# A change to a kernel

A Trainium2 kernel in Tile. Each change is traced through the code before it is run; then its result is given, and at the end why.

## The inputs

From the reference program:

~~~python
D_MODEL = 1024
BATCH = 1
SEQ = 1024
DEPTH = 1
DEC_BATCH = 8
DEC_SEQ = 1
PAST_LEN = 8192
PAGE_SIZE = 128
N_HEADS = 8
HEAD_K = D_MODEL // N_HEADS
HEAD_V = D_MODEL // N_HEADS
D_HGRN = N_HEADS * HEAD_K
D_CONV = D_MODEL
CONV_W = 3
N_META = 16
CHUNK = 32
EPS = 1e-6
SPLIT_WIDTHS = (D_HGRN, D_HGRN, N_HEADS * HEAD_V, N_HEADS * HEAD_V,
                D_CONV, D_CONV, D_CONV, D_CONV, D_MODEL, D_MODEL)
D_IN = sum(SPLIT_WIDTHS)
kernel_name = "hgrn2_shortconv_gated_hybrid_step"
_drawn_inputs = setup_inputs
def setup_inputs(seed: int = 0) -> dict:
    key = jax.random.key(seed)
    ks = jax.random.split(key, 16)
    f32 = jnp.float32
    nrm = lambda k, s, sc: jax.random.normal(k, s, f32) * sc
    return {
        "x_prompt": nrm(ks[0], (BATCH, SEQ, D_MODEL), 1.0),
        "x_sample": nrm(ks[1], (DEC_BATCH, DEC_SEQ, D_MODEL), 1.0),
        "state_hgrn": nrm(ks[2], (DEPTH, DEC_BATCH, N_HEADS, HEAD_K, HEAD_V), 0.5),
        "state_conv": nrm(ks[3], (DEPTH, DEC_BATCH, CONV_W - 1, D_CONV), 0.5),
        "meta_tokens": nrm(ks[4], (N_META, D_MODEL), 1.0),
        "w_in": nrm(ks[5], (DEPTH, D_MODEL, D_IN), D_MODEL ** -0.5),
        "norm_pre": 1.0 + nrm(ks[6], (DEPTH, D_MODEL), 0.02),
        "norm_post": 1.0 + nrm(ks[7], (DEPTH, D_MODEL), 0.02),
        "lb_logits": nrm(ks[8], (DEPTH + 1, D_HGRN), 0.5),
        "hgrn_norm": 1.0 + nrm(ks[9], (DEPTH, HEAD_V), 0.02),
        "conv_w": nrm(ks[10], (DEPTH, CONV_W, D_CONV), CONV_W ** -0.5),
        "w_a": nrm(ks[11], (DEPTH, N_HEADS * HEAD_V, D_MODEL), (N_HEADS * HEAD_V) ** -0.5),
        "w_b": nrm(ks[12], (DEPTH, D_CONV, D_MODEL), D_CONV ** -0.5),
        "w_o": nrm(ks[13], (DEPTH, D_MODEL, D_MODEL), D_MODEL ** -0.5),
    }
def setup_inputs(seed=0):
    import zlib
    import numpy as np
    out = dict(_drawn_inputs(seed))
    spreads = {}
    factors = {'norm_post': 11.742, 'hgrn_norm': 12.387}
    for name, (base, spread) in spreads.items():
        noise = np.random.default_rng([zlib.crc32(name.encode()), seed]).standard_normal(out[name].shape)
        drawn = base * np.exp(spread * noise) if base else spread * noise
        out[name] = __import__('jax').numpy.asarray(drawn.astype(out[name].dtype))
    for name, factor in factors.items():
        out[name] = (out[name] * factor).astype(out[name].dtype)
    return out
~~~

## The kernel

This version passes the check below. Parts that the changes do not touch are left out, as marked.

~~~python
from contextlib import ExitStack
import concourse.bass as bass
import concourse.tile as tile
from concourse import mybir
from concourse.masks import make_identity
from concourse._compat import with_exitstack
F32 = mybir.dt.float32
F32R = mybir.dt.float32r
I32 = mybir.dt.int32
U8 = mybir.dt.uint8
AF = mybir.ActivationFunctionType
ALU = mybir.AluOpType
EPS = 1e-6
HL = 524
# ... lines 15 to 17 left out
def cap(t, off, dims):
    a = t[:]
    return bass.AP(a.tensor, a.offset + off, ap=[list(a.ap[0])] + [list(d) for d in dims])
@with_exitstack
def hybrid_step(ctx: ExitStack, tc: tile.TileContext,
# ... lines 23 to 26 left out
    vec, act, pool, pe, sync = nc.vector, nc.scalar, nc.gpsimd, nc.tensor, nc.sync
    const = ctx.enter_context(tc.tile_pool(name="const", bufs=1))
# ... lines 29 to 31 left out
    psh = ctx.enter_context(tc.tile_pool(name="psh", bufs=4, space=bass.MemoryType.PSUM))
    xp = x_prompt[0]
    xs = x_sample.rearrange("b s d -> (b s) d")
    def abank():
        return psg.tile([128, 512], F32, name="ga", tag="ga")
    def bbank():
        return psg.tile([128, 512], F32, name="gb", tag="gb")
    def hbank():
        return psh.tile([128, 512], F32, name="h", tag="h")
    BUFS = {"x": 2, "zs": 2, "w": 3, "wq": 5, "sm": 2, "cs": 2, "sc": 2, "st": 5}
    def slot(tag, n=NX, dt=F32):
        return sb.tile([128, n], dt, name=tag, tag=tag, bufs=BUFS.get(tag, 1))
    ident = const.tile([128, 128], F32, name="ident")
    make_identity(nc, ident)
    ones_r = const.tile([128, 128], F32R, name="ones_r")
    ones = ones_r[:, 0:128].bitcast(F32)
    one_ = slot("sm", 512)
    pool.memset(one_[:, 0:128], 1.0)
    act.copy(ones_r, one_[:, 0:128])
    half = const.tile([128, 8], F32, name="half")
    pool.memset(half, -0.5)
# ... lines 53 to 68 stand in the diff
        pool.tensor_tensor(out=out, in0=out, in1=half[0:rows, 0:n], op=ALU.pow)
    def small(n):
        return slot("st", n)
    def split(src, hi, lo, eng=None):
        act.copy(hi, src)
        (eng or vec).tensor_tensor(out=lo, in0=src, in1=hi.bitcast(F32), op=ALU.subtract)
    def load_quarter(src, kk):
        raw = slot("wq", HL)[:, 0:512]
        sync.dma_start(raw.rearrange("p (k c) -> p k c", k=4),
                       src[512 * kk:512 * kk + 512].rearrange("(k p) c -> p k c", p=128))
        return raw
    def weight(src, hi="w", lo="w", eng=None, places=None):
        raws = [load_quarter(src, kk) for kk in range(2)]
        hi, lo = places or (slot(hi, 1024, F32R), slot(lo, 1024, F32R))
        for kk in range(2):
            split(raws[kk], hi[:, 512 * kk:512 * kk + 512], lo[:, 512 * kk:512 * kk + 512], eng)
        return hi, lo
    def sec_of(sec, m):
        c0 = 1024 * sec + 128 * m
        return w_in[0][:, c0:c0 + 128]
    def mm3(pt, wh, wl, xh, xl, first, last, onto=False):
        pe.matmul(pt, wh, xh, start=first, stop=False, skip_group_check=onto)
        pe.matmul(pt, wh, xl, start=False, stop=False, skip_group_check=onto)
        pe.matmul(pt, wl, xh, start=False, stop=last, skip_group_check=onto)
    def factor(j):
        return slot(f"s{j}h", 4 * HL, F32R), slot(f"s{j}l", 4 * HL, F32R)
    def at(b, k):
        return tuple(p[:, HL * k:HL * k + HL] for p in b)
    def whole(h, l, out):
        pool.tensor_tensor(out=out, in0=h.bitcast(F32), in1=l.bitcast(F32), op=ALU.add)
# ... lines 99 to 101 left out
    def weave(main, n_main, side, weights):
        total, due, k = float(sum(weights)), 0.0, 0
        for i in range(n_main):
            next(main, None)
            while k < len(weights) and due + 0.5 * weights[k] <= (i + 1) * total / n_main:
                due += weights[k]
                k += 1
                next(side, None)
        drain(side)
# ... lines 111 to 116 stand in the diff
    rows_of = const.tile([128, 4], I32, name="rows_of")
    pool.iota(rows_of, pattern=[[256, 4]], base=255, channel_multiplier=-1)
    wpre, scratch = slot("x", 1024), slot("zs", 1024)
    def load_chunk(c):
        xt = norm[c] = slot(NT[c], 1024)
        if c % 2:
            pool.indirect_dma_start(xt[:, 0:1024], None, xp,
# ... lines 124 to 173 stand in the diff
    def small_parts(src, to):
        here = [[HL, 4], [1, 12]]
        split(src.rearrange("p (k c) -> p k c", k=4), cap(to[0], 512, here), cap(to[1], 512, here))
    def comp(t, base, blocks, b, B):
        return cap(t, base, [[2 * B, blocks], [b, 2], [1, B]])
    tiles = [{} for _ in range(8)]
    vd = [kept.tile([8, 128], F32, name=f"vd{m}", tag=f"vd{m}") for m in range(8)]
    later = []
    def flush():
        todo, later[:] = later[:], []
        for f in todo:
            f()
    def of_head(m, t, h, c0, n):
        if t not in tiles[m]:
            tiles[m][t] = slot(t)
        return tiles[m][t][:, HL * h + c0:HL * h + c0 + n]
    def added(pt, s, out=None):
        if s is None:
            return pt
        out = s if out is None else out
        vec.tensor_tensor(out=out, in0=pt, in1=s, op=ALU.add)
        return out
    def sigmoid(y, n, out=None):
        sg = slot("cs", HL - 256)[:, 0:n] if out is None else out
        act.activation(out=sg, in_=y, func=AF.Sigmoid)
        return sg
    def i_out(m, h, c0, n, pt, s):
        out = of_head(m, "it", h, c0, n)
        if s is None:
            act.copy(out, pt)
        else:
            added(pt, s, out)
    def f_out(m, h, c0, n, pt, s):
        out = of_head(m, "f", h, c0, n)
        sigmoid(added(pt, s, out), n, out)
        act.activation(out=out, in_=out, func=AF.Identity, scale=omlb[:, m:m + 1], bias=lb[:, m:m + 1])
    def q_out(m, h, c0, n, pt, s):
        out = of_head(m, "x", h, c0, n)
        y = added(pt, s)
        sg = sigmoid(y, n)
        later.append(lambda: (vec if s is None else pool).tensor_tensor(out=out, in0=y, in1=sg, op=ALU.mult))
    def z_out(m, h, c0, n, pt, s):
        out = of_head(m, "zs", h, c0, n)
        y = added(pt, s)
        sg = sigmoid(y, n)
        later.append(lambda: vec.scalar_tensor_tensor(out=out, in0=y, scalar=hnorm, in1=sg, op0=ALU.mult, op1=ALU.mult))
    W_HG = [0.8, 1.7, 1.7, 1.8, 1.4, 1.2, 1.9, 3.3] + [3.2] * 5 + [2.2] + [0.8, 0.8, 0.8, 1.9, 1.9, 1.2, 1.2, 1.2, 1.2]
    def hgrn(m):
# ... lines 222 to 229 stand in the diff
            for j in range(4):
                c0 = HL * g + 128 * j
                pe.transpose(pt[:, 128 * j:128 * j + 128], src[:, c0:c0 + 128], ident)
            act.copy(to[:, 512 * g:512 * g + 512], pt)
        turned(iT, V, 0)
        yield
        both = [[HL, 2], [1, 512]]
        kms = slot("u", 1024)
        vec.tensor_tensor(out=cap(kms, 0, [[512, 2], [1, 512]]), in0=cap(K, 0, both), in1=cap(X, 0, both), op=ALU.mult)
        turned(iT, V, 1)
        yield
        dh, dl = slot("kt", 1024, F32R), slot("s", 1024, F32R)
        act.copy(dh[:, 0:1024], kms[:, 0:1024])
        vec.tensor_tensor(out=cap(X, 0, both), in0=cap(X, 0, both), in1=cap(F, 0, both), op=ALU.mult)
        ex = slot("ex", 24)
        pool.tensor_copy(cap(ex, 0, [[12, 2], [1, 12]]), cap(iT, 512, [[HL, 2], [1, 12]]))
        yield
        vec.tensor_tensor(out=dl[:, 0:1024], in0=kms[:, 0:1024], in1=dh[:, 0:1024].bitcast(F32), op=ALU.subtract)
        pt = hbank()
        pe.transpose(pt[0:24, 0:128], ex, ident)
        vms = slot("vms", 128)
# ... lines 251 to 256 stand in the diff
        parts = slot("ee", 1024, F32R)
        ph, pl = parts[:, 0:512], parts[:, 512:1024]
        act.copy(ph, kms[:, 0:512])
        yield
        vec.tensor_tensor(out=pl, in0=kms[:, 0:512], in1=ph.bitcast(F32), op=ALU.subtract)
        A = slot("a", 1024)
        pts = [hbank(), hbank()]
        for g, pt in enumerate(pts):
            pe.matmul(pt, ones_r, dh[:, 512 * g:512 * g + 512], start=True, stop=False)
            pe.matmul(pt, ones_r, dl[:, 512 * g:512 * g + 512], start=False, stop=True)
        yield
        for g, pt in enumerate(pts):
            vec.tensor_tensor(out=cap(A, 512 * g, [[128, 4], [1, 128]]), in0=cap(pt, 0, [[128, 4], [1, 128]]),
                              in1=cap(ident, 0, [[0, 4], [1, 128]]), op=ALU.mult)
        got = hbank()
        pe.matmul(got, ones_r, ph, start=True, stop=False)
        pe.matmul(got, ones_r, pl, start=False, stop=True)
        yield
        def meta_keys():
            em = slot("em", 16)
            pool.tensor_tensor(out=cap(K, 517, [[HL, 2], [2, 4]]), in0=cap(K, 517, [[HL, 2], [2, 4]]),
# ... lines 278 to 288 left out
        ee = slot("ee", 1024)
        kmt, S0 = ee[0:24, 0:128], ee[:, 128:256]
        ke = slot("ke", 24)
        def place_scores(l, pt):
            B = 1 << l
# ... lines 294 to 300 left out
            for r in range(128 // B):
                ps, cols = slice(B * r, B * r + B), [[128, 4], [1, B]]
                off, base = B * (r - r % 2), (512 if r % 2 else B)
                part = lambda t, o: bass.AP(t.tensor, t.offset + o, ap=[list(t.ap[0])] + cols)
                act.copy(part(A[ps], base + off), part(pt[ps], B * r))
        eb, eo = F, 0
        for l in range(7):
            B = 1 << l
# ... lines 309 to 370 left out
        def read_half(g):
# ... lines 372 to 379 left out
            ms = small(4)
            for j in range(4):
                act.activation(out=onb[:, 512 * g + 128 * j:512 * g + 128 * j + 128],
                               in_=pt[:, 128 * j:128 * j + 128], func=AF.Square,
                               scale=128.0 ** -0.5, accum_out=ms[:, j:j + 1])
            rs = small(4)
# ... lines 386 to 399 left out
        yield
        chain(0, p0)
        p1 = new_states(1)
        yield
        chain(1, p1)
        r0 = read_half(0)
        yield
# ... lines 407 to 409 left out
        yield
        scaled(1, *r1)
        b0 = back(0)
        yield
        gated(0, b0)
        b1 = back(1)
        yield
        gated(1, b1)
# ... lines 418 to 539 stand in the diff
        def add(p):
            if p < len(pairs):
                a11, a21, a22 = raws[p, 0, 0], raws[p, 1, 0], raws[p, 1, 1]
                s2, s3 = sums[p] = [slot("sm", 512)[:, 0:512] for _ in range(2)]
                pool.tensor_tensor(out=s3, in0=a11, in1=a21, op=ALU.subtract)
                pool.tensor_tensor(out=a21, in0=a21, in1=a22, op=ALU.add)
                pool.tensor_tensor(out=s2, in0=a21, in1=a11, op=ALU.subtract)
        def source(i):
            p, j = divmod(i, 7)
            s2, s3 = sums.get(p, (None, None))
            if j == 6:
                return s2
            return (raws[p, 0, 0], raws[p, 0, 1], s2, raws[p, 1, 0], s3, raws[p, 1, 1])[j] if j != 2 else s2
        def high(i):
            if i < 7 * len(pairs):
                w = ops[i] = slot("w", 1024, F32R)
                act.copy(w[:, 0:512], source(i))
        def low(i):
            p, j = divmod(i, 7)
            if i < 7 * len(pairs):
                w = ops[i]
                (pool if j in pairs[p][2] else vec).tensor_tensor(
                    out=w[:, 512:1024], in0=source(i), in1=w[:, 0:512].bitcast(F32), op=ALU.subtract)
                if j == 2:
                    s2 = sums[p][0]
                    pool.tensor_tensor(out=s2, in0=raws[p, 0, 1], in1=s2, op=ALU.subtract)
        for r, kk in ((0, 0), (0, 1), (1, 0), (1, 1)):
            load(0, r, kk)
        for i in range(2):
# ... lines 569 to 574 stand in the diff
            held = {}
            for j in range(7):
                i = 7 * p + j
                if j == 0:
                    load(p + 1, 0, 0)
                    load(p + 1, 0, 1)
                if j in (1, 2):
                    load(p + 1, 1, j - 1)
                if j == 3:
                    pc = [bbank(), bbank()]
                w = ops.pop(i)
                dst = (pa, pb, pa, pc, pa, pa, pc)[j] if j > 2 else (pa, pb, pa)[j]
                onto = j in (2, 4, 5, 6)
                if j in (0, 2, 4):
                    held[j] = slot("sc", HL)
                for c, ((c0, n), pt) in enumerate(zip(chunks, dst)):
                    o = pt[:, 0:n]
                    for k in range(4):
                        xh, xl = at(factors[j], k)
                        mm3(o, w[:, 128 * k:128 * k + 128], w[:, 512 + 128 * k:640 + 128 * k],
                            xh[:, c0:c0 + n], xl[:, c0:c0 + n], k == 0 and not onto, k == 3, onto)
                    flush()
# ... lines 597 to 614 stand in the diff
        while later:
            flush()
    def head_pairs(m):
        def pair(secs, outs, n):
            return (tuple(sec_of(x, m) for x in secs), chunks_of(n), () if m else (1, 3, 5),
                    lambda r, h, c0, w, pt, s: outs[r](m, h, c0, w, pt, s), lambda: None)
        return [pair((2, 1), (i_out, f_out), HL), pair((0, 3), (q_out, z_out), HY)]
    NEW = 128
    conv = {}
    def u_pair(m):
        got = []
        def u_out(h, c0, n, a):
            C, U = got
            b = C[:, HL * h + c0:HL * h + c0 + n]
            eng = pool if h else vec
            j = c0 // 128
            cols = lambda v, o, dims: bass.AP(v.tensor, v.offset + o, ap=[list(v.ap[0])] + dims)
            eng.tensor_tensor(out=cap(U, (520 if h else 2) + 130 * j, [[130, 2], [1, 128]]),
                              in0=cols(a, 0, [[128, 2], [1, 128]]), in1=cols(b, 0, [[128, 2], [1, 128]]), op=ALU.mult)
            if n > 256:
                eng.tensor_tensor(out=U[:, 1040 + 6 * h:1046 + 6 * h], in0=a[:, 256:262], in1=b[:, 256:262], op=ALU.mult)
        def evac(r, h, c0, n, pt, s):
            if not got:
                got.extend((slot("it"), slot("x", 1052)))
            C = got[0]
            if r == h:
                vec.tensor_tensor(out=C[:, HL * h + c0:HL * h + c0 + n], in0=pt, in1=s, op=ALU.add)
            elif s is None:
                u_out(h, c0, n, pt)
            else:
                vec.tensor_tensor(out=s, in0=pt, in1=s, op=ALU.add)
                u_out(h, c0, n, s)
        def end():
            U = got[1]
            smp = [[6, 2], [1, 4]]
            pool.tensor_copy(U[:, 0:2], cap(U, 1045, [[-1, 2]]))
            pool.tensor_copy(cap(U, 130, [[130, 3], [1, 2]]), cap(U, 521, [[130, 3], [-1, 2]]))
            pool.tensor_copy(cap(U, 648, [[130, 4], [1, 2]]), cap(U, 129, [[130, 4], [-1, 2]]))
            pool.tensor_copy(cap(cx, NEW + 18 * m, [[1, 2]]), cap(U, 911, [[-1, 2]]))
            pool.tensor_copy(cap(cx, NEW + 18 * m + 2, [[2, 8]]), cap(cx, 16 * m + 1, [[2, 8]]))
            pool.tensor_copy(cap(cx, NEW + 18 * m + 3, [[8, 2], [2, 4]]), cap(U, 1040, smp))
            T = conv[m] = slot("zs", NY)
            def taps(h):
                d4 = [[130, 4], [1, 128]]
                o4 = cap(T, HY * h, [[128, 4], [1, 128]])
                sh = (520 + 2, 520 + 1, 520) if h else (0, 1, 2)
                act.activation(out=o4, in_=cap(U, sh[0], d4), func=AF.Copy, scale=tap(0, m))
                for j in (1, 2):
                    vec.scalar_tensor_tensor(out=o4, in0=cap(U, sh[j], d4), scalar=tap(j, m), in1=o4,
                                             op0=ALU.mult, op1=ALU.add)
            def sample_taps():
                ts = cap(T, 512, [[HY, 2], [1, 4]])
                past = lambda r: cap(cx, 16 * m + r, [[8, 2], [2, 4]])
                vec.tensor_scalar(out=ts, in0=past(0), scalar1=tap(0, m), scalar2=None, op0=ALU.mult)
                vec.scalar_tensor_tensor(out=ts, in0=past(1), scalar=tap(1, m), in1=ts, op0=ALU.mult, op1=ALU.add)
                vec.scalar_tensor_tensor(out=ts, in0=cap(U, 1040, smp), scalar=tap(2, m), in1=ts,
                                         op0=ALU.mult, op1=ALU.add)
            later.append(lambda: (taps(0), later.append(lambda: (taps(1), sample_taps()))))
        return (sec_of(5, m), sec_of(6, m)), chunks_of(518), (), evac, end
    def b_pair(m):
        def evac(r, h, c0, n, pt, s):
# ... lines 676 to 687 stand in the diff
                lambda: sync.dma_start(ob_d[m], conv[m][:, 0:NY]))))
        return (sec_of(4, m), sec_of(7, m)), chunks_of(HY), (), evac, end
    def gate_pair(sec, m, dst):
        def evac(r, h, c0, n, pt, s):
            out = slot("cs", HL - 256)[:, 0:n] if s is None else s
            sigmoid(added(pt, s), n, out)
            sync.dma_start(dst[m + r][:, HY * h + c0:HY * h + c0 + n], out)
        return (sec_of(sec, m), sec_of(sec, m + 1)), chunks_of(HY), (), evac, lambda: None
    def context_out():
        for g in range(2):
            pt = hbank()
            for j in range(4):
                c = NEW + 18 * (4 * g + j)
                pe.transpose(pt[0:18, 128 * j:128 * j + 128], cx[:, c:c + 18], ident)
            nct = slot("sm", 512)
# ... lines 703 to 750 stand in the diff
    def one(*tags, dt=F32R):
        return [place(t, 1, dt)[0] for t in tags]
    RAWS = ("it", "u", "v", "a", "ee")
    def fill(src, parts, ks, places):
        raws = {}
        for k in ks:
            raws[k] = slot(RAWS[k % 5], NY)
            sync.dma_start(raws[k], src[k])
            if src is oz_d:
                pool.tensor_copy(cap(raws[k], 512, [[HY, 2], [1, 4]]), cap(smpz, 8 * k, [[4, 2], [1, 4]]))
        his, los = places
        for k, hi, lo in zip(ks, his, los):
            split(raws[k][:, 0:NY], hi, lo)
            parts[k] = hi, lo
    def in_factor(j):
        return place(f"s{j}h", 2), place(f"s{j}l", 2)
    pa, pb = {}, {}
    tail = {j: lambda ks=ks, f=f: fill(oz_d, pa, ks, in_factor(f))
            for j, ks, f in ((0, (0, 1), 0), (1, (2, 3), 1), (2, (4, 5), 2), (3, (6, 7), 3))}
    gates = [gate_pair(8, m, ga_d) for m in (0, 2, 4, 6)] + [gate_pair(9, m, gb_d) for m in (0, 2, 4, 6)]
# ... lines 771 to 788 stand in the diff
        banks = [b() for b in ((hbank,) * 4 if y_gemm.n % 2 else (abank, abank, bbank, bbank))]
        y_gemm.n += 1
        for k in range(8):
            ks = slice(128 * k, 128 * k + 128)
            xh, xl = parts[k]
            for (h, c0, n), pt in zip(CH_Y, banks):
                o = HY * h + c0
                mm3(pt[:, 0:n], wh[:, ks], wl[:, ks], xh[:, o:o + n], xl[:, o:o + n], k == 0, k == 7)
        for (h, c0, n), pt in zip(CH_Y, banks):
            evac(slice(HY * h + c0, HY * h + c0 + n), pt[:, 0:n])
# ... lines 799 to 803 left out
    def w_y(w, m):
        return weight(w[0][:, 128 * m:128 * m + 128], lo=("f", "s")[m % 2])
# ... lines 806 to 864 left out
    def residual(rows, y, ms, xt, dst):
        rs = small(1)
        vec.tensor_scalar(out=rs[0:rows], in0=ms[0:rows, 0:1], scalar1=ms[0:rows, 1:2], scalar2=EPS,
                          op0=ALU.add, op1=ALU.add)
# ... lines 869 to 878 left out
        vec.tensor_tensor(out=y[0:rows, hs], in0=src, in1=wpost[0:rows, hs], op=ALU.mult)
    def token_in(t):
        xt = [slot("wq", 512)[:, 0:512] for h in range(2)]
# ... lines 882 to 884 left out
    def out_step(t, h, k, pt):
        ts, hs = slice(128 * t, 128 * t + 128), slice(512 * h, 512 * h + 512)
        gh, gl = gp[k]
        wh, wl = wo[k]
        mm3(pt, gh[:, ts], gl[:, ts], wh[:, hs], wl[:, hs], k == 0, k == 7)
    banks = {(t, h): (abank, bbank, hbank, hbank)[t]() for t in range(4) for h in range(2)}
    for k in range(8):
        for (t, h), pt in banks.items():
            out_step(t, h, k, pt)
    for t in range(4):
        xt, y, ms = token_in(t), slot(("w", "x")[t % 2], 1024), small(2)
# ... lines 896 to 898 left out
    xt, y, yl, ms = slot("f", 1024), slot("w", 1024), slot("s", 1024), small(2)
    sync.dma_start(xt[0:8, 0:1024], xs)
    xt = [xt[:, 512 * h:512 * h + 512] for h in range(2)]
    for h in range(2):
        hs = slice(512 * h, 512 * h + 512)
        pt = abank()
# ... lines 905 to 910 left out
        vec.tensor_tensor(out=y[0:8, hs], in0=y[0:8, hs], in1=yl[0:8, hs], op=ALU.add)
        half_out(8, y[0:8, hs], y, ms, h)
    residual(8, y, ms, xt, y_sample.rearrange("b s d -> (b s) d"))
    for t in range(4, 8):
        xt, y, ms = token_in(t), slot(("w", "x")[t % 2], 1024), small(2)
# ... lines 916 to 925 left out
def kernel(**inputs):
# ... lines 927 to 931 left out
    for name in _INS:
        a = _np.ascontiguousarray(inputs[name])
        arrays[f"in_{name}_dram"] = a
        args.append(nc.dram_tensor(f"in_{name}_dram", a.shape, mybir.dt.from_np(a.dtype), kind="ExternalInput").ap())
    for i, (shape, dtype) in enumerate(_OUTS):
        dt = mybir.dt.from_np(_np.dtype(dtype))
        args.append(nc.dram_tensor(f"out_{i}_dram", shape, dt, kind="ExternalOutput").ap())
# ... lines 939 to 942 left out
~~~

## The check

Each version is built for the chip and then run in the instruction-level simulator with its race detector on. The run must end, and the outputs must be finite and agree with the reference within bounds. A version can fail by a data race, a semaphore race, a deadlock, NaN or inf, wrong values, a read of memory that it has not written, or a refusal by the build. The simulator fills memory that was never written with NaN and refuses most reads of bytes that still belong to an earlier tile. Tile gives a tile its slot at its first write; tiles of one tag take their slots in the order in which the code first writes them, while other ready work may be reordered; a deadlock over slots is found when the kernel is built. The race detector takes semaphore waits and drains, with what follows from them, as order. Queue order serves between TensorE's matmuls and transposes, except in the row-tile case below; on another engine it does not order a compute instruction's write after an earlier compute instruction's read, whatever the distance. It also counts as data races, when nothing orders them, two engines on one PSUM bank and 32-partition quadrant, reads included; two matmuls from different row tiles of one tiling mode into one bank and quadrant; and two Pool instructions in which different Q7 cores both read or both write the same 16 partitions, the cores being counted from each operand's start partition. A wait on an engine's compute instruction covers its earlier compute instructions. Most reads of SBUF or PSUM bytes last written under another tensor's name are refused, padding included.

## Change 1, to the kernel above

~~~diff
--- before.py
+++ after.py
@@ -53,16 +53,6 @@
     smpv = const.tile([128, 8, 4, 8], F32, name="smpv")
     smpz = const.tile([128, 64], F32, name="smpz")
     cx = const.tile([128, 272], F32, name="cx")
-    masks = const.tile([128, 5, 4, 128], U8, name="masks")
-    pi, fi = slot("sc", 128, I32), slot("sc", 128, I32)
-    pool.iota(pi[:, 0:128], pattern=[[0, 128]], base=0, channel_multiplier=1)
-    pool.iota(fi[:, 0:128], pattern=[[1, 128]], base=0, channel_multiplier=0)
-    for l in range(5):
-        if l:
-            for t in (pi, fi):
-                vec.tensor_scalar(out=t[:, 0:128], in0=t[:, 0:128], scalar1=1, scalar2=None, op0=ALU.logical_shift_right)
-        vec.tensor_tensor(out=masks[:, l], in0=cap(pi, 0, [[0, 4], [1, 128]]), in1=cap(fi, 0, [[0, 4], [1, 128]]),
-                          op=ALU.is_equal)
     def rsqrt(out, ms):
         rows, n = ms.shape[0], ms.shape[1]
         pool.tensor_scalar(out=out, in0=ms, scalar1=EPS, scalar2=None, op0=ALU.add)
@@ -111,6 +101,8 @@
     def chunks_of(n):
         return (0, 256), (256, n - 256)
     CH_Y = tuple((h, c0, n) for h in range(2) for c0, n in chunks_of(HY))
+    ordered = ExitStack()
+    ordered.enter_context(tc.manual_schedule())
     b11, b21, t2, b12, t3, t4, b22 = (factor(j) for j in range(7))
     NT = ("u", "a", "s", "ee", "kt", "v", "x", "zs")
     norm = {}
@@ -124,50 +116,62 @@
                                     bass.IndirectOffsetOnAxis(ap=rows_of[:, c // 2:c // 2 + 1], axis=0))
         else:
             sync.dma_start(xt[:, 0:1024], xp[128 * c:128 * c + 128, :])
-    def normalise(rows, xt):
-        ms = small(1)
-        act.activation(out=scratch[0:rows], in_=xt[0:rows, 0:1024], func=AF.Square, scale=1.0 / 32.0,
+    scale = {}
+    def square(c, rows=128):
+        ms, rs = small(1), small(1)
+        act.activation(out=scratch[0:rows], in_=norm[c][0:rows, 0:1024], func=AF.Square, scale=1.0 / 32.0,
                        accum_out=ms[0:rows])
-        rs = small(1)
         rsqrt(rs[0:rows], ms[0:rows])
-        vec.scalar_tensor_tensor(out=xt[0:rows, 0:1024], in0=xt[0:rows, 0:1024], scalar=rs[0:rows, 0:1],
-                                 in1=wpre[0:rows], op0=ALU.mult, op1=ALU.mult)
-    def turn(xt, kk, to, c0):
-        pt = hbank()
+        scale[c] = rs
+    def normalise(c, rows=128):
+        xt = norm[c][0:rows, 0:1024]
+        vec.scalar_tensor_tensor(out=xt, in0=xt, scalar=scale[c][0:rows, 0:1], in1=wpre[0:rows],
+                                 op0=ALU.mult, op1=ALU.mult)
+    turned_ = {}
+    def turn(c, kk):
+        pt = turned_[c, kk] = hbank()
         for k in range(4):
-            pe.transpose(pt[:, 128 * k:128 * k + 128], xt[:, 512 * kk + 128 * k:512 * kk + 128 * k + 128], ident)
+            pe.transpose(pt[:, 128 * k:128 * k + 128], norm[c][:, 512 * kk + 128 * k:512 * kk + 128 * k + 128], ident)
+    def turn_high(c, kk, to):
         here = [[HL, 4], [1, 128]]
-        split(cap(pt, 0, [[128, 4], [1, 128]]), cap(to[0], c0, here), cap(to[1], c0, here))
-    def prep_chunk(c):
-        xt = norm[c]
-        normalise(128, xt)
+        act.copy(cap(to[0], 128 * (c // 2), here), cap(turned_[c, kk], 0, [[128, 4], [1, 128]]))
+    def turn_low(c, kk, to):
+        here = [[HL, 4], [1, 128]]
+        vec.tensor_tensor(out=cap(to[1], 128 * (c // 2), here), in0=cap(turned_.pop((c, kk)), 0, [[128, 4], [1, 128]]),
+                          in1=cap(to[0], 128 * (c // 2), here).bitcast(F32), op=ALU.subtract)
+    def turns(c):
         for kk in range(2):
-            turn(xt, kk, ((b11, b12), (b21, b22))[kk][c % 2], 128 * (c // 2))
+            turn(c, kk)
+    def highs(c):
+        for kk in range(2):
+            turn_high(c, kk, ((b11, b12), (b21, b22))[kk][c % 2])
+    def lows(c):
+        for kk in range(2):
+            turn_low(c, kk, ((b11, b12), (b21, b22))[kk][c % 2])
     def block(c, kk):
         return norm[c][:, 512 * kk:512 * kk + 512]
     def less(out, a, b, eng):
         eng.tensor_tensor(out=out, in0=a, in1=b, op=ALU.subtract)
-    def sums12(i, e1=None, e2=None):
+    def sums12(i):
         c = 2 * i
-        less(block(c + 1, 0), block(c + 1, 0), block(c, 0), e1 or pool)
-        less(block(c + 1, 1), block(c + 1, 1), block(c + 1, 0), e2 or vec)
-    def sums34(i, e1=None, e2=None):
+        less(block(c + 1, 0), block(c + 1, 0), block(c, 0), vec)
+        less(block(c + 1, 1), block(c + 1, 1), block(c + 1, 0), vec)
+    def sums34(i):
         c = 2 * i
-        less(block(c, 0), block(c + 1, 1), block(c, 0), e1 or pool)
-        less(block(c, 1), block(c, 1), block(c + 1, 1), e2 or pool)
+        less(block(c, 0), block(c + 1, 1), block(c, 0), pool)
+        less(block(c, 1), block(c, 1), block(c + 1, 1), pool)
     def load_small():
-        xt = slot("k", 1024)
+        xt = norm["s"] = slot("k", 1024)
         sync.dma_start(xt[0:16, 0:1024], meta_tokens)
         sync.dma_start(xt[16:24, 0:1024], xs)
-        return xt
-    def prep_small(xt):
-        normalise(24, xt)
-        B = slot("sm", 192)
+    def turn_small():
+        pts = [hbank(), hbank()]
         for kk in range(2):
-            pt = hbank()
             for k in range(4):
                 c0 = 512 * kk + 128 * k
-                pe.transpose(pt[:, 24 * k:24 * k + 24], xt[0:24, c0:c0 + 128], ident[0:24, 0:24])
+                pe.transpose(pts[kk][:, 24 * k:24 * k + 24], norm["s"][0:24, c0:c0 + 128], ident[0:24, 0:24])
+        B = slot("cs", 192)
+        for kk, pt in enumerate(pts):
             act.copy(cap(B, 96 * kk, [[12, 4], [48, 2], [1, 4]]), cap(pt, 16, [[24, 4], [4, 2], [1, 4]]))
             act.copy(cap(B, 96 * kk + 4, [[12, 4], [48, 2], [1, 8]]), cap(pt, 15, [[24, 4], [-8, 2], [-1, 8]]))
         return [B[:, 48 * i:48 * i + 48] for i in range(4)]
@@ -222,8 +226,6 @@
         X, F, iT, ZS = (tiles[m][t] for t in ("x", "f", "it", "zs"))
         K = slot("k")
         act.activation(out=K, in_=F, func=AF.Copy, scale=-1.0, bias=1.0)
-        for i, t in enumerate((F, X, ZS)):
-            pool.tensor_copy(cap(smpv, 32 * m + 8 * i, [[4, 2], [1, 4]]), cap(t, 512, [[HL, 2], [1, 4]]))
         V = slot("v", 1024)
         def turned(src, to, g):
             pt = hbank()
@@ -251,6 +253,8 @@
         act.copy(vms[0:24], pt[0:24, 0:128])
         sync.dma_start(vd[m][0:4], vms[0:4])
         sync.dma_start(vd[m][4:8], vms[12:16])
+        for i, t in enumerate((F, X, ZS)):
+            pool.tensor_copy(cap(smpv, 32 * m + 8 * i, [[4, 2], [1, 4]]), cap(t, 512, [[HL, 2], [1, 4]]))
         yield
         vec.tensor_tensor(out=comp(kms, 0, 256, 1, 1), in0=comp(K, 0, 256, HL + 1, 1), in1=comp(X, 1, 256, HL - 1, 1),
                           op=ALU.mult)
@@ -418,122 +422,25 @@
         for h in range(2):
             sync.dma_start(oz_d[m][:, HY * h:HY * h + HY], ZS[:, HL * h:HL * h + HY])
         yield
-    load_chunk(0)
-    sync.dma_start(wpre, norm_pre.broadcast_to([128, 1024]))
-    load_chunk(2)
-    pv = slot("sm", 512)
-    sync.dma_start(pv[0:16, 0:128], lb_logits.rearrange("j (m c) -> (j m) c", c=128))
-    sync.dma_start(pv[16:40, 0:128], conv_w[0].rearrange("j (m c) -> (j m) c", c=128))
-    sync.dma_start(pv[40:41, 0:128], hgrn_norm)
-    pvp = hbank()
-    pe.transpose(pvp[:, 0:41], pv[0:41, 0:128], ident[0:41, 0:41])
-    vecs = const.tile([128, 41], F32, name="vecs")
-    act.copy(vecs, pvp[:, 0:41])
-    hnorm = vecs[:, 40:41]
-    def tap(j, m):
-        return vecs[:, 16 + 8 * j + m:17 + 8 * j + m]
-    lbt = const.tile([128, 4, 8], F32, name="lbt")
-    lb, omlb, mx, e1 = lbt[:, 0], lbt[:, 1], lbt[:, 2], lbt[:, 3]
-    vec.tensor_tensor(out=mx, in0=vecs[:, 0:8], in1=vecs[:, 8:16], op=ALU.max)
-    vec.tensor_tensor(out=lb, in0=vecs[:, 0:8], in1=mx, op=ALU.subtract)
-    vec.tensor_tensor(out=e1, in0=vecs[:, 8:16], in1=mx, op=ALU.subtract)
-    act.activation(out=lb, in_=lb, func=AF.Exp)
-    act.activation(out=e1, in_=e1, func=AF.Exp)
-    vec.tensor_tensor(out=e1, in0=e1, in1=lb, op=ALU.add)
-    vec.reciprocal(out=e1, in_=e1)
-    vec.tensor_tensor(out=lb, in0=lb, in1=e1, op=ALU.mult)
-    vec.tensor_scalar(out=omlb, in0=lb, scalar1=-1.0, scalar2=1.0, op0=ALU.mult, op1=ALU.add)
-    wp = (t4[0][:, 0:1024], t4[1][:, 0:1024])
-    def plain(h, c0, n):
-        banks = abank()[:, 0:n], bbank()[:, 0:n]
-        for (wh, wl), pt in zip((wi, wf), banks):
-            for k in range(8):
-                xh, xl = at(((b11, b12), (b21, b22))[k // 4][h], k % 4)
-                ks = slice(128 * k, 128 * k + 128)
-                mm3(pt, wh[:, ks], wl[:, ks], xh[:, c0:c0 + n], xl[:, c0:c0 + n], k == 0, k == 7)
-        def rest():
-            for out, pt in zip((i_out, f_out), banks):
-                out(0, h, c0, n, pt, None)
-        return rest
-    def part(to, which, i):
-        turn(norm[2 * i + (which in (1, 2))], which in (2, 4), to, 128 * i)
-    C0, C1 = chunks_of(HL)
-    wi = weight(sec_of(2, 0), eng=pool)
-    prep_chunk(0)
-    load_chunk(1)
-    prep_chunk(2)
-    wf = weight(sec_of(1, 0), eng=pool, places=wp)
-    load_chunk(3)
-    for c in (4, 6):
-        load_chunk(c)
-    xsmall = load_small()
-    for c in (5, 7):
-        load_chunk(c)
-    done = plain(0, *C0)
-    prep_chunk(1)
-    prep_chunk(3)
-    done()
-    done = plain(1, *C0)
-    prep_chunk(4)
-    prep_chunk(6)
-    blocks = prep_small(xsmall)
-    for b, to in zip(blocks, (b11, b12, b21, b22)):
-        small_parts(b, to)
-    done()
-    sums12(0)
-    sums12(1)
-    part(t2, 2, 0)
-    done = plain(0, *C1)
-    prep_chunk(5)
-    prep_chunk(7)
-    s11, s12, s21, s22 = blocks
-    for out, a, b, to in ((s12, s12, s11, None), (s22, s22, s12, t2), (s11, s22, s11, t3), (s21, s21, s22, None)):
-        less(out, a, b, vec)
-        if to:
-            small_parts(out, to)
-    done()
-    part(t2, 2, 1)
-    sums12(2)
-    sums12(3)
-    done = plain(1, *C1)
-    part(t2, 2, 2)
-    part(t2, 2, 3)
-    for i in range(4):
-        sums34(i)
-    done()
-    factors = [b11, b21, t2, b12, t3, t4, b22]
-    def later_sets():
-        part(b12, 1, 0)
-        part(b12, 1, 1)
-        small_parts(s12, b12)
-        yield
-        part(b12, 1, 2)
-        part(b12, 1, 3)
-        yield
-        for i in range(4):
-            part(t3, 3, i)
-            if i % 2:
-                yield
-        small_parts(s21, t4)
-        for i in range(4):
-            part(t4, 4, i)
-            if i % 2:
-                yield
-        cp = hbank()
-        for h in range(2):
-            cst = slot("sc", 512)
-            sync.dma_start(cst[0:16, 0:512],
-                           state_conv[0].rearrange("b j d -> (b j) d")[:, 512 * h:512 * h + 512])
-            for m in range(4):
-                pe.transpose(cp[:, 64 * h + 16 * m:64 * h + 16 * m + 16], cst[0:16, 128 * m:128 * m + 128],
-                             ident[0:16, 0:16])
-        vec.tensor_copy(cx[:, 0:128], cp[:, 0:128])
-        yield
     def spilled(name):
         return [kept.tile([128, NY], F32, name=f"{name}{m}", tag=f"{name}{m}") for m in range(8)]
     oz_d, ob_d, ga_d, gb_d = (spilled(n) for n in ("oz", "ob", "ga", "gb"))
     def strassen(pairs, tail):
         raws, sums, ops = {}, {}, {}
+        def after(j, c, c0, n, o, of_c, held, evac, end):
+            cols = slice(c0, c0 + n)
+            if j in (0, 2, 4):
+                act.copy(held[j][:, cols], o)
+            if j == 1:
+                evac(0, 0, c0, n, o, held[0][:, cols])
+            if j == 4:
+                evac(1, 1, c0, n, of_c[:, 0:n], held[4][:, cols])
+            if j == 5:
+                evac(1, 0, c0, n, o, None)
+            if j == 6:
+                evac(0, 1, c0, n, o, held[2][:, cols])
+                if c:
+                    end()
         def load(p, r, kk):
             if p < len(pairs):
                 raws[p, r, kk] = load_quarter(pairs[p][0][r], kk)
@@ -569,6 +476,7 @@
             high(i)
             low(i)
         add(0)
+        yield
         for p, (_, chunks, _, evac, end) in enumerate(pairs):
             spare = p % 2 and p >= FREE_H
             pa, pb = [hbank() if spare else abank() for _ in range(2)], [bbank(), bbank()]
@@ -597,18 +505,7 @@
                     (low if c else high)(i + 2)
                     if j == 4 and c:
                         add(p + 1)
-                    if j in (0, 2, 4):
-                        act.copy(held[j][:, c0:c0 + n], o)
-                    if j == 1:
-                        evac(0, 0, c0, n, o, held[0][:, c0:c0 + n])
-                    if j == 4:
-                        evac(1, 1, c0, n, pc[c][:, 0:n], held[4][:, c0:c0 + n])
-                    if j == 5:
-                        evac(1, 0, c0, n, o, None)
-                    if j == 6:
-                        evac(0, 1, c0, n, o, held[2][:, c0:c0 + n])
-                        if c:
-                            end()
+                    later.append(lambda a=(j, c, c0, n, o, pc[c] if j > 2 else None, held, evac, end): after(*a))
                     if c and p == len(pairs) - 1 and j in tail:
                         tail[j]()
                     yield
@@ -676,12 +573,12 @@
             t = conv[m][:, HY * h + c0:HY * h + c0 + n]
             y = added(pt, s)
             if r == 0:
-                (vec if h else pool).tensor_tensor(out=t, in0=t, in1=y, op=ALU.mult)
+                vec.tensor_tensor(out=t, in0=t, in1=y, op=ALU.mult)
             else:
                 sg = sigmoid(y, n)
                 def rest():
-                    (pool if h else vec).tensor_tensor(out=sg, in0=y, in1=sg, op=ALU.mult)
-                    later.append(lambda: vec.tensor_tensor(out=t, in0=t, in1=sg, op=ALU.mult))
+                    vec.tensor_tensor(out=sg, in0=y, in1=sg, op=ALU.mult)
+                    vec.tensor_tensor(out=t, in0=t, in1=sg, op=ALU.mult)
                 later.append(rest)
         def end():
             later.append(lambda: later.append(lambda: later.append(
@@ -703,48 +600,56 @@
             act.copy(nct[0:18], pt[0:18])
             sync.dma_start(conv_p_out[0, 0][:, 512 * g:512 * g + 512], nct[0:2])
             sync.dma_start(conv_s_out[0].rearrange("b j d -> (b j) d")[:, 512 * g:512 * g + 512], nct[2:18])
-    def sample_step(m):
-        f, q, z, kk = (cap(smpv, 32 * m + 8 * i, [[1, 8]]) for i in range(4))
-        sin, vb = slot("a", 1024), slot("ee", 1024)
+    def sample_state(m):
+        sin, vb = slot(("a", "u")[m % 2], 1024), slot(("ee", "v")[m % 2], 1024)
         sync.dma_start(sin.rearrange("p (b v) -> p b v", b=8), state_hgrn[0, :, m].rearrange("b k v -> k b v"))
         vda = vd[m][:]
         sync.dma_start(vb.rearrange("p (b v) -> p b v", b=8),
                        bass.AP(vda.tensor, vda.offset, ap=[[0, 128], [128, 8], [1, 128]]))
-        pool.tensor_scalar(out=kk, in0=f, scalar1=-1.0, scalar2=1.0, op0=ALU.mult, op1=ALU.add)
-        s3 = [[128, 8], [1, 128]]
-        over = lambda i: cap(smpv, 32 * m + 8 * i, [[1, 8], [0, 128]])
-        yield
-        vec.tensor_tensor(out=cap(sin, 0, s3), in0=cap(sin, 0, s3), in1=over(0), op=ALU.mult)
-        yield
-        pool.tensor_tensor(out=cap(vb, 0, s3), in0=cap(vb, 0, s3), in1=over(3), op=ALU.mult)
-        yield
-        vec.tensor_tensor(out=sin, in0=sin, in1=vb, op=ALU.add)
-        sync.dma_start(hgrn_s_out[0, :, m].rearrange("b k v -> k b v"), sin.rearrange("p (b v) -> p b v", b=8))
-        yield
-        vec.tensor_copy(cap(qz, 0, [[33, 8]]), q)
-        pt = hbank()
-        for b in (0, 2, 4, 6, 1, 3, 5, 7):
-            q0 = 32 * (b // 2)
-            pe.matmul(pt[q0:q0 + 32, 0:128], qz[:, 32 * b:32 * b + 32], sin[:, 128 * b:128 * b + 128],
-                      start=(b % 2 == 0), stop=(b % 2 == 1))
-        act.copy(vb[:, 0:128], pt[:, 0:128])
-        yield
-        pt = hbank()
-        pe.transpose(pt[:, 0:128], vb[:, 0:128], ident)
-        ov, o3 = cap(pt, 0, [[34, 4], [1, 2]]), [[2, 4], [1, 2]]
-        so = slot("so", 24)
-        act.activation(out=cap(so, 0, o3), in_=ov, func=AF.Square)
-        vec.tensor_tensor(out=cap(so, 8, o3), in0=ov, in1=cap(smpv, 32 * m + 16, o3), op=ALU.mult)
-        yield
-        pt = hbank()
-        pe.matmul(pt[:, 0:8], ones, so[:, 0:8], start=True, stop=True)
-        vec.tensor_scalar(out=so[:, 16:24], in0=pt[:, 0:8], scalar1=1.0 / 128.0, scalar2=None, op0=ALU.mult)
-        rsqrt(so[:, 16:24], so[:, 16:24])
-        vec.tensor_tensor(out=smpz[:, 8 * m:8 * m + 8], in0=so[:, 8:16], in1=so[:, 16:24], op=ALU.mult)
-        yield
+        return sin, vb
+    N_SAMPLE = 10
     def sample_steps():
+        loaded = sample_state(0)
         for m in range(8):
-            yield from sample_step(m)
+            f, q, z, kk = (cap(smpv, 32 * m + 8 * i, [[1, 8]]) for i in range(4))
+            sin, vb = loaded
+            pool.tensor_scalar(out=kk, in0=f, scalar1=-1.0, scalar2=1.0, op0=ALU.mult, op1=ALU.add)
+            if m < 7:
+                loaded = sample_state(m + 1)
+            yield
+            s3 = [[128, 8], [1, 128]]
+            over = lambda i: cap(smpv, 32 * m + 8 * i, [[1, 8], [0, 128]])
+            vec.tensor_tensor(out=cap(sin, 0, s3), in0=cap(sin, 0, s3), in1=over(0), op=ALU.mult)
+            pool.tensor_copy(cap(qz, 0, [[33, 8]]), q)
+            yield
+            vec.tensor_tensor(out=cap(vb, 0, s3), in0=cap(vb, 0, s3), in1=over(3), op=ALU.mult)
+            yield
+            vec.tensor_tensor(out=sin, in0=sin, in1=vb, op=ALU.add)
+            sync.dma_start(hgrn_s_out[0, :, m].rearrange("b k v -> k b v"), sin.rearrange("p (b v) -> p b v", b=8))
+            yield
+            pt = hbank()
+            for b in (0, 2, 4, 6, 1, 3, 5, 7):
+                q0 = 32 * (b // 2)
+                pe.matmul(pt[q0:q0 + 32, 0:128], qz[:, 32 * b:32 * b + 32], sin[:, 128 * b:128 * b + 128],
+                          start=(b % 2 == 0), stop=(b % 2 == 1))
+            yield
+            act.copy(vb[:, 0:128], pt[:, 0:128])
+            yield
+            pt = hbank()
+            pe.transpose(pt[:, 0:128], vb[:, 0:128], ident)
+            yield
+            ov, o3 = cap(pt, 0, [[34, 4], [1, 2]]), [[2, 4], [1, 2]]
+            so = slot("so", 24)
+            act.activation(out=cap(so, 0, o3), in_=ov, func=AF.Square)
+            vec.tensor_tensor(out=cap(so, 8, o3), in0=ov, in1=cap(smpv, 32 * m + 16, o3), op=ALU.mult)
+            yield
+            pt = hbank()
+            pe.matmul(pt[:, 0:8], ones, so[:, 0:8], start=True, stop=True)
+            yield
+            act.activation(out=so[:, 16:24], in_=pt[:, 0:8], func=AF.Copy, scale=1.0 / 128.0)
+            rsqrt(so[:, 16:24], so[:, 16:24])
+            pool.tensor_tensor(out=smpz[:, 8 * m:8 * m + 8], in0=so[:, 8:16], in1=so[:, 16:24], op=ALU.mult)
+            yield
     def place(tag, n, dt=F32R):
         t = slot(tag, n * NX, dt)
         return [t[:, NX * i:NX * i + NY] for i in range(n)]
@@ -771,18 +676,187 @@
     stream_of = [head_pairs(0)[1]]
     for m in range(1, 8):
         vf, qz_ = head_pairs(m)
-        stream_of += [vf, gates[m - 1], qz_]
+        stream_of += [gates[m - 1], vf, qz_]
     stream_of += [gates[7]] + [f(m) for m in range(8) for f in (u_pair, b_pair)]
     FREE_H = 25
     stream = strassen(stream_of, tail)
-    weave(stream, 14, later_sets(), [2, 2, 1.7, 1.7, 1.7, 1.7, 2.5])
+    C0, C1 = chunks_of(HL)
+    factors = [b11, b21, t2, b12, t3, t4, b22]
+    load_chunk(0)
+    load_chunk(1)
+    load_chunk(3)
+    sync.dma_start(wpre, norm_pre.broadcast_to([128, 1024]))
+    load_chunk(2)
+    ri = [load_quarter(sec_of(2, 0), kk) for kk in range(2)]
+    pv = slot("sm", 512)
+    sync.dma_start(pv[0:16, 0:128], lb_logits.rearrange("j (m c) -> (j m) c", c=128))
+    sync.dma_start(pv[16:40, 0:128], conv_w[0].rearrange("j (m c) -> (j m) c", c=128))
+    sync.dma_start(pv[40:41, 0:128], hgrn_norm)
+    rf = [load_quarter(sec_of(1, 0), kk) for kk in range(2)]
+    load_chunk(4)
+    load_chunk(6)
+    load_small()
+    wi, wf = (tuple(p[:, 0:1024] for p in t) for t in (t3, t4))
+    def w_high(r, w, kk):
+        act.copy(w[0][:, 512 * kk:512 * kk + 512], r[kk])
+    def w_low(r, w, kk):
+        ks = slice(512 * kk, 512 * kk + 512)
+        pool.tensor_tensor(out=w[1][:, ks], in0=r[kk], in1=w[0][:, ks].bitcast(F32), op=ALU.subtract)
+    def plain(w, h, c0, n):
+        pt = (abank if w is wi else bbank)()[:, 0:n]
+        for k in range(8):
+            xh, xl = at(((b11, b12), (b21, b22))[k // 4][h], k % 4)
+            ks = slice(128 * k, 128 * k + 128)
+            mm3(pt, w[0][:, ks], w[1][:, ks], xh[:, c0:c0 + n], xl[:, c0:c0 + n], k == 0, k == 7)
+        return lambda: (i_out if w is wi else f_out)(0, h, c0, n, pt, None)
+    square(0)
+    load_chunk(5)
+    square(2)
+    load_chunk(7)
+    normalise(0)
+    turns(0)
+    square(1)
+    normalise(2)
+    highs(0)
+    turns(2)
+    lows(0)
+    for kk in range(2):
+        w_high(ri, wi, kk)
+        w_low(ri, wi, kk)
+    highs(2)
+    lows(2)
+    pvp = hbank()
+    pe.transpose(pvp[:, 0:41], pv[0:41, 0:128], ident[0:41, 0:41])
+    vecs = const.tile([128, 41], F32, name="vecs")
+    act.copy(vecs, pvp[:, 0:41])
+    hnorm = vecs[:, 40:41]
+    def tap(j, m):
+        return vecs[:, 16 + 8 * j + m:17 + 8 * j + m]
+    lbt = const.tile([128, 4, 8], F32, name="lbt")
+    lb, omlb, mx, e1 = lbt[:, 0], lbt[:, 1], lbt[:, 2], lbt[:, 3]
+    vec.tensor_tensor(out=mx, in0=vecs[:, 0:8], in1=vecs[:, 8:16], op=ALU.max)
+    vec.tensor_tensor(out=lb, in0=vecs[:, 0:8], in1=mx, op=ALU.subtract)
+    vec.tensor_tensor(out=e1, in0=vecs[:, 8:16], in1=mx, op=ALU.subtract)
+    act.activation(out=lb, in_=lb, func=AF.Exp)
+    act.activation(out=e1, in_=e1, func=AF.Exp)
+    vec.tensor_tensor(out=e1, in0=e1, in1=lb, op=ALU.add)
+    vec.reciprocal(out=e1, in_=e1)
+    vec.tensor_tensor(out=lb, in0=lb, in1=e1, op=ALU.mult)
+    vec.tensor_scalar(out=omlb, in0=lb, scalar1=-1.0, scalar2=1.0, op0=ALU.mult, op1=ALU.add)
+    for kk in range(2):
+        w_high(rf, wf, kk)
+        w_low(rf, wf, kk)
+    square(3)
+    normalise(1)
+    e1 = plain(wi, 0, *C0)
+    turns(1)
+    normalise(3)
+    highs(1)
+    turns(3)
+    lows(1)
+    e2 = plain(wf, 0, *C0)
+    square(4)
+    normalise(4)
+    highs(3)
+    lows(3)
+    e1()
+    turns(4)
+    square(6)
+    normalise(6)
+    highs(4)
+    lows(4)
+    e2()
+    e1 = plain(wi, 1, *C0)
+    turns(6)
+    square("s", 24)
+    normalise("s", 24)
+    highs(6)
+    lows(6)
+    e2 = plain(wf, 1, *C0)
+    square(5)
+    normalise(5)
+    s11, s12, s21, s22 = turn_small()
+    for b, to in ((s11, b11), (s12, b12), (s21, b21), (s22, b22)):
+        small_parts(b, to)
+    e1()
+    turns(5)
+    square(7)
+    normalise(7)
+    highs(5)
+    lows(5)
+    e2()
+    e1 = plain(wi, 0, *C1)
+    turns(7)
+    for out, a, b in ((s12, s12, s11), (s22, s22, s12), (s11, s22, s11), (s21, s21, s22)):
+        less(out, a, b, vec)
+    small_parts(s22, t2)
+    highs(7)
+    lows(7)
+    e2 = plain(wf, 0, *C1)
+    for i in range(4):
+        sums12(i)
+    next(stream)
+    for i in range(4):
+        sums34(i)
+    e1()
+    turn(1, 1)
+    turn(3, 1)
+    e2()
+    e1 = plain(wi, 1, *C1)
+    for c in (1, 3):
+        turn_high(c, 1, t2)
+        turn_low(c, 1, t2)
+    turn(5, 1)
+    turn(7, 1)
+    e2 = plain(wf, 1, *C1)
+    for c in (5, 7):
+        turn_high(c, 1, t2)
+        turn_low(c, 1, t2)
+    e1()
+    later.append(e2)
+    masks = const.tile([128, 5, 4, 128], U8, name="masks")
+    def later_sets():
+        todo = [(c + 1, 0, b12) for c in (0, 2, 4, 6)] + [(c, 0, t3) for c in (0, 2, 4, 6)]
+        todo += [(c, 1, t4) for c in (0, 2, 4, 6)]
+        for n in range(0, 14, 2):
+            for c, kk, to in todo[n:n + 2]:
+                turn(c, kk)
+            if n == 2:
+                small_parts(s12, b12)
+            if n == 4:
+                small_parts(s11, t3)
+                small_parts(s21, t4)
+            for c, kk, to in todo[n - 2:n] if n else ():
+                turn_high(c, kk, to)
+                turn_low(c, kk, to)
+            yield
+        cst = slot("v", 1024)
+        sync.dma_start(cst[0:16, 0:1024], state_conv[0].rearrange("b j d -> (b j) d"))
+        pf = slot("k", 256, I32)
+        pool.iota(pf[:, 0:128], pattern=[[0, 128]], base=0, channel_multiplier=1)
+        pool.iota(pf[:, 128:256], pattern=[[1, 128]], base=0, channel_multiplier=0)
+        for l in range(5):
+            if l:
+                vec.tensor_scalar(out=pf[:, 0:256], in0=pf[:, 0:256], scalar1=1, scalar2=None,
+                                  op0=ALU.logical_shift_right)
+            vec.tensor_tensor(out=masks[:, l], in0=cap(pf, 0, [[0, 4], [1, 128]]), in1=cap(pf, 128, [[0, 4], [1, 128]]),
+                              op=ALU.is_equal)
+        yield
+        cp = hbank()
+        for m in range(8):
+            pe.transpose(cp[:, 16 * m:16 * m + 16], cst[0:16, 128 * m:128 * m + 128],
+                         ident[0:16, 0:16])
+        act.copy(cx[:, 0:128], cp[:, 0:128])
+        yield
+    weave(stream, 14, later_sets(), [1] * 9)
     for m in range(8):
         weave(stream, 42, hgrn(m), W_HG)
     qz = slot("kt", 256)
     pool.memset(qz, 0.0)
-    weave(stream, 14 * 14, sample_steps(), [1] * 64)
+    weave(stream, 14 * 14, sample_steps(), [1] * (8 * N_SAMPLE))
     drain(stream)
     context_out()
+    ordered.close()
     merged = place("s4h", 2, F32) + place("s4l", 2, F32) + place("s5h", 2, F32) + place("s5l", 2, F32)
     def y_gemm(w, parts, evac):
         wh, wl = w
~~~

### Trace

1. Hunks in order.
- H1 removes the `masks` block and its two "sc" tiles `pi`, `fi`.
- H2 opens `tc.manual_schedule()`, closed after `context_out()`.
- H3 splits `normalise` and `turn` into `square`, `normalise`, `turn`, `turn_high`, `turn_low`. It touches "st" tiles, `hbank` tiles held in `turned_`, and moves `B` from "sm" to "cs".
- H4 and H5 move the `smpv` copies later in `hgrn`.
- H6 removes the old prologue and adds `after`.
- H7 adds a `yield` after `add(0)`.
- H8 defers `after` through `later`.
- H9 moves the `b_pair` products to `vec`.
- H10 rewrites the sample steps with prefetch on tags a/u and ee/v.
- H11 reorders the stream and adds the new prologue, with `wi` in `t3` and `wf` in `t4`, and a new `later_sets`.

2. `manual_schedule`. The name `ordered` suggests issue in program order, which is the stricter case: a slot whose release comes later on the same engine cannot be had. The steps below use that reading. With reordering, each slot count only becomes easier.

3. Prologue slots.
- "x" (2): `wpre`, then chunk 6. "zs" (2): `scratch`, then chunk 7.
- `e1()` and `e2()` write "it" and "f", which are free.
- "wq" (5): `ri` 2 and `rf` 2 are read by `w_low` well before `next(stream)` loads four quarters.
- "st" (5): each `square` takes two. `rs` of chunk 0 is released by `normalise(0)`, which precedes `square(1)`, so the ring turns.
- `hbank` (4): `turns(0)` and `turns(2)` hold four. `pvp` follows `lows(0)`. `turn_small` comes after `lows(6)` and takes two. None exceeds four.

4. Tag "cs", absent from pressure before, has 2 slots. `B` is live until `small_parts(s21, t4)`. `f_out` passes `out` to `sigmoid`, so it takes no "cs" tile. The first `q_out` of the stream is examined in step 11.

5. `abank`/`bbank`. The psg pool size is left out. `e1 = plain(wi,1,C1)` is evacuated by `e1()`. `e2` goes to `later` and is flushed after the first stream chunk. Pair 0's `pb` needs two `bbank` at j=1, and by then `e2` has been issued. As for `wf` in `t4`, its matmuls were issued before, so the later writes to `t4` are tracked write-after-read edges.

6. The first weave has `n_main=14`, nine weights of 1 and a total of 9. Side step k runs after main step i when k+0.5 ≤ (i+1)·9/14.
- k0 runs after i=0 (0.64), k1 after i=2 (1.93), k2 after i=3 (2.57), k3 after i=5 (3.86), k4 after i=6 (4.5 ≤ 4.5).
- k5 runs after i=8 (5.79), k6 after i=10 (7.07), k7 after i=11, k8 after i=13.
- `next(stream)` consumed the new yield, so i = 2j+c.
- Side step k is n=2k and evacuates `todo[n-2:n]`.

7. Question: is `b12` rewritten before j=3 reads it? `factors[3]` is `b12`, read at i=6 (columns 0:256) and i=7 (columns 256:516).
- n=2 (k1) writes chunks 1 and 3, columns 0:256, plus the small part.
- n=4 (k2, after i=3) writes chunks 5 and 7, columns 256:512.
Both come before i=6, so this closes.

8. Question: is `t3` rewritten before j=4 reads it? It is read at i=8 (columns 0:256) and i=9 (columns 256:516).
- n=6 (k3) evacuates `todo[4:6]`, chunks 0 and 2, columns 0:256.
- n=8 (k4, after i=6) evacuates chunks 4 and 6. In floating point 7·9.0/14 = 63/14 = 4.5 exactly, so the step does run there.
- The small part comes at n=4.
All are in time.

9. Question: is `t4` rewritten before j=5 reads it? It is read at i=10 (0:256) and i=11 (256:516).
- n=10 (k5, after i=8) evacuates `todo[8:10]`, columns 0:256.
- n=12 (k6, after i=10) evacuates `todo[10:12]`, columns 256:512, before i=11.
This is tight but ordered. `todo[12:14]` is empty, so the last trip turns nothing.

10. `hbank` in `later_sets`: two new tiles plus two pending make four. Pair 0 is not `spare`, so it takes none.

11. "x" and "zs" for head 0. `q_out` at j=1 is deferred twice: `after` for i=2 runs at i=3, and the multiply is flushed at i=4. It writes a new "x" tile, which takes `wpre`'s slot, released at `normalise(7)`. `z_out` takes `scratch`'s slot, released at `square(7)`. For "cs", `B` holds one slot until k2 (after i=3). The first `sg` is written at i=3 into the other slot. The second `sg` is written at i=4, after `B`'s last reads. Within that flush the list is [multiply of chunk 0, `after` of chunk 1], so two slots suffice.

12. Deferred `after` against PSUM reuse. `held[0]` copies `pa[c]` after j=0, and j=2 accumulates onto it.
- The copy for (0,c) is issued at the next flush, one chunk later. The j=2 matmuls are four chunks later.
- (2,1) is copied at the flush of (3,0), before j=4.
- (4,0) is copied at the flush of (4,1), before (5,0).
- (4,1) is copied at the flush of (5,0), before (5,1).
- `pc[c]` is read in the same `after`, before j=6.
- `pb[1]` is evacuated at (2,0), before `pc` at j=3.
- `pa[0]` of (5,0) is evacuated by (6,0), and `pa[1]` by (6,1).
- `pc[1]` is evacuated at the next pair's (0,0), before its j=1 `pb`.
Every read precedes the overwrite.

13. "sc" (2): `held[0]` is read by `after(1,c)`, long before `held[4]` is first written. The next `held[0]` is first written at flush (0,1), after `held[2]`'s last read at flush (0,0), except where `q_out` defers a multiply on `y`, which is `s`. That lambda precedes `after(0,0)` in the same list. `held[4]` is older than the new tile, and its last read comes before `held[2]`'s, so the count closes.

14. Question: are head m's tiles complete when `hgrn(m)` starts? `hgrn(0)` begins after main step 0 of its weave (0.4 ≤ total/42), when `after(6,1)` has been flushed.
- For the pair (q,z), `evac(0,1)` is `q_out` at h=1, columns 256 onward. Its multiply into X is deferred again, to main step 1.
- The first side step reads only F and iT, since the `smpv` copy was moved out of it.
- The weights sum to 13.8+16+2.2+11 = 43.0, or 1.024 per step. k1 needs 0.8+0.85 = 1.65 ≤ 2.05, so it runs after i=1.
- That flush has issued the multiply by then, so `cap(X,0,both)` is written before it is read.
- For m≥1 the order gate, vf, qz ends each window with qz, which gives the same timing.

15. The new order starts vf(m+1) at step 14, writing "it" (1 slot) at about step 17 and "f" at about step 25. Head m's reads of iT finish in its first steps. F's last read lies in left-out lines. The old order wrote "f" earlier, so this change only relaxes it.

16. Masks. `pf` on "k" follows `norm["s"]`, last read in `turn_small`. `cst` on "v" follows chunk 5, last turned at n=2. Both `iota` write partition-aligned halves. `masks` is filled at k7, before `hgrn(0)`, and `cx` at k8.

17. Sample steps have ten yields per m, matching `N_SAMPLE`. Alternate tags give each prefetch a slot released two heads earlier: `vb` of m−1 is last read by the transpose before the load for m+1. The `pool` copy into `qz` reads SBUF only. The 140 main steps of weave are 196, and 46 pairs... the stream has 1+21+1+16 = 39 pairs, 25 before the sample weave and 14 within it, matching `14 * 14`; the figure of 140 is withdrawn. `smpz` is final at side step 80, due when 79.5 ≤ (i+1)·80/196, so i=194. The tail's `fill` reads `smpz[8k]` for k=6,7 at j=3, c=1 of the last pair, i=189. Head 7's write is therefore issued after that read.

18. Test of that finding. Before the change there were 64 steps, with the last due at 63.5·196/64 → i=194 too. Generator code up to a yield runs on that `next`, so the old write also came at k=63, after i=189. The tail could then read unwritten `smpz` in the passing code, which contradicts its pass. The count of `gates[7]` resolves it: the `hgrn` weaves consume 14+8·42 = 350 steps, which is 25 pairs, while pairs before the u/b run number 1+21+1 = 23. So 39−25 = 14 pairs remain, as counted, and the timing stands: the last pair covers i=182..195.

19. The lines that call `tail[j]()` are printed: `j in tail`, keys 0..3. `fill` for ks (6,7) at i=189 reads `smpz[56:64]` in both versions before its write by this arithmetic. Lines 799 to 864, which may patch or ignore these columns, are left out. A read of unwritten memory in the sample columns fails the check. The passing version shares this order, so the printed change adds no new fault for head 7. Head 6 ends at k=69, i=170, in time. The slots differ though: `fill` takes "u", "v" at i=183 (k=1) and i=185 (k=2), while head 7's `sin` ("u") and `vb` ("v") are live until k=74 (i=182) and k=76 (i=187). The "v" load at i=185 waits for the transpose at i=187 on PE. Its `split` writes `s1h`, and the `act.copy` sits on ACT in front of later work. `vb`'s copy (k=75, due at 75.5·2.45 = 184.98, after i=184) precedes it. The transpose follows the matmuls of i=186 and 187, which need `high` only from earlier chunks (i+2 beyond the last pair is skipped), so there is no cycle.

20. Weighing. No fault is certain. The riskiest access is the "v" reuse at i=185, closed by the `act.copy(vb[:, 0:128], ...)` being issued first. The late `smpz` write has the same order as before. A slot deadlock under program order is the remaining risk. The forecast is a pass.

Verdict before the run: it passes the check (chance of passing: 62 in 100).

### Result

The version read memory that it had not written, or went out of bounds.

~~~text
RuntimeError: Attempt to read data for sbuf tensor smpz_81 (id: 11) accessed memory that's uninitialized
~~~

## Trying a fix

Step 17 found it: the unwritten `smpz_81` bytes are head 7's `smpz[56:64]`. Step 18's comparison fails: the old generator yielded 7 times per head, 56 for 64 weights, ending at i=169. `N_SAMPLE = 10` removed that slack. The samples must finish before the last pair's `fill` calls.

~~~diff
--- before.py
+++ after.py
@@ -854,5 +854,5 @@
     qz = slot("kt", 256)
     pool.memset(qz, 0.0)
-    weave(stream, 14 * 14, sample_steps(), [1] * (8 * N_SAMPLE))
+    weave(stream, 13 * 14, sample_steps(), [1] * (8 * N_SAMPLE))
     drain(stream)
     context_out()
~~~

Side step 79 now falls due when 79.5 ≤ (i+1)·80/182, at i=180, and `drain(stream)` then runs the last pair. Its first `fill` is at i=183, so every `smpz` write and head 7's use of "u" and "v" precede it. Tiles and bank counts stay as they were, with the sample steps only slightly denser. The remaining risk is a race or wrong value that the early stop hid, which weighs less than the closed order. Chance of passing: 85 in 100.

The patched version passed the check.

The run confirms that the samples now finish in time; it did not go on a chip. The patch cures the fault and gives up the overlap of the sample steps with the last pair. "The samples must finish before the last pair's `fill` calls" asks too much: columns 56:64 are first read by `tail[3]`, at i=189. By the same count, three or more spare weights after the 80 in the original `14 * 14` call would also put the last write before that read (83 weights: i=187); this was not run.

## Why change 1 failed

Tile's dependencies follow the traced order, so a read traced before its writer gets no wait on it. The order comes from `weave`, which places side steps by weight alone and knows nothing of what `tail` reads. Before the change, eight weights beyond the generator's own steps kept the last write early. A chip would be harmed too (not run): stale bytes would enter the sample columns of `raws[7]` and be split into `pa`.

The trace in hindsight. Step 17 found the fault ("Head 7's write is therefore issued after that read"), and step 18 dismissed it: "Before the change there were 64 steps, with the last due at 63.5·196/64 → i=194 too." It took the number of weights for the number of side steps, although the removed `sample_step` is printed in the diff and its yields can be counted.

Step 18 noticed that its figure "contradicts its pass", but recounted the pairs rather than the yields. Step 19's "in both versions" and step 20's "the same order as before" rest on that count and are false. Step 19 also leaned on the left-out lines, although the printed read of unwritten `smpz` was enough to forecast the refusal.

The aside in step 19, "i+2 beyond the last pair is skipped", does not apply at i=186 and 187: these are j=2, where `high` and `low` of j=4 still run. The matmuls there do not need them. The "v" reuse caused no deadlock at build, and the patched version moves it clear. Step 15 puts the first write of "f" at about step 25, but `evac(1, 1, ...)` at j=4, c=0 belongs to step 22 and is flushed at step 23; this slip has no part in the failure.

To carry over. When a change alters the yields, the weights or the number of main steps of a `weave` call, count the actual yields in both versions and place its last write against the first reader in the main stream. If the count makes the passing version look faulty too, recount that version before dropping the finding.
